# A change to a kernel

A Trainium2 kernel in raw Bass. Each change is traced through the code before it is run; then its result is given, and at the end why.

## The inputs

From the reference program:

~~~python
D_MODEL = 1024
BATCH = 1
SEQ = 256
DEPTH = 2
CHUNK = 64
Q_BLOCK = 128
N_A_LAYERS = DEPTH // 2
N_B_LAYERS = DEPTH - N_A_LAYERS
RWKV_HEAD = 64
RWKV_HEADS = D_MODEL // RWKV_HEAD
DECAY_LORA = 64
ICLR_LORA = 64
GATE_LORA = 160
LNX_EPS = 64e-5
MLA_HEADS = 16
QK_NOPE = 64
QK_ROPE = 32
V_HEAD = 64
Q_LORA = 384
KV_LORA = 256
ROPE_THETA = 10000.0
NEG_INF = -1e30
D_FF = 2816
CONV_W = 3
NORM_EPS = 1e-6
ROPE_THETA_2 = 500000.0
ROPE_FRACTION = 4
N_MIXERS = 2
DIFF_HEAD_DIM = 64
DIFF_HEADS = D_MODEL // (2 * DIFF_HEAD_DIM)
DIFF_V_DIM = 2 * DIFF_HEAD_DIM
DSA_HEAD_DIM = 64
DSA_HEADS = D_MODEL // DSA_HEAD_DIM
DSA_Q_RANK = D_MODEL // 4
IDX_HEADS = 8
IDX_DIM = 64
TOPK_MAX = 256
D_FF_2 = 4 * D_MODEL
N_DIFF_LAYERS = (DEPTH + 1) // 2
N_DSA_LAYERS = DEPTH // 2
_drawn_inputs = setup_inputs
def setup_inputs(seed=0):
    out = dict(first_inputs(seed))
    for name, value in second_inputs(seed + 1).items():
        if name != "x":
            out[name + "_2"] = value
    return out
def setup_inputs(seed=0):
    import zlib
    import numpy as np
    out = dict(_drawn_inputs(seed))
    spreads = {}
    factors = {'ffn_conv_b': 4.873,
     'a_w1': 6.473,
     'a_w2': 6.807,
     'norm_mix_2': 4.338,
     'norm_mlp_2': 3.507,
     'diff_q_norm_2': 8.0,
     'diff_k_norm_2': 8.0,
     'diff_lam_q1_2': 4.913,
     'diff_lam_k1_2': 8.0,
     'diff_subln_2': 5.899,
     'dsa_cq_norm_2': 7.153,
     'dsa_q_norm_2': 8.0,
     'dsa_k_norm_2': 8.0}
    for name, (base, spread) in spreads.items():
        noise = np.random.default_rng([zlib.crc32(name.encode()), seed]).standard_normal(out[name].shape)
        drawn = base * np.exp(spread * noise) if base else spread * noise
        out[name] = __import__('jax').numpy.asarray(drawn.astype(out[name].dtype))
    for name, factor in factors.items():
        out[name] = (out[name] * factor).astype(out[name].dtype)
    return out
~~~

## The kernel

This version passes the check below. Parts that the changes do not touch are left out, as marked.

~~~python
from contextlib import ExitStack
import math
import numpy as np
import concourse.bass as bass
from concourse import mybir
F32 = mybir.dt.float32
F32R = mybir.dt.float32r
I32 = mybir.dt.int32
ALU = mybir.AluOpType
ACT = mybir.ActivationFunctionType
AX_X = mybir.AxisListType.X
P = 128
T = 256
NT = T // P
D = 1024
KT = D // P
# ... lines 17 to 56 left out
def program(nc, d, out_d):
# ... lines 58 to 61 left out
    with ctx:
        place = {}
        free = [nc.sbuf_base + -nc.sbuf_base % 32]
        def sb(name, shape, dt=F32):
            place[name] = free[0]
            free[0] += 4 * math.prod(shape[1:]) + (-4 * math.prod(shape[1:])) % 32
            return nc.alloc_sbuf_tensor_at(name, shape, dt, offset=place[name])
        def over(name, base, at, shape, dt=F32R):
            return nc.alloc_sbuf_tensor_at(name, shape, dt, offset=place[base] + 4 * at)
        def sem(name):
            return ctx.enter_context(nc.semaphore(name))
        ps = ctx.enter_context(nc.psum_tensor("ps", [P, 8, 512], F32))
# ... lines 74 to 79 stand in the diff
        rows = sb("rows", [P, NROW])
        con = sb("con", [P, NCON])
        masks = sb("masks", [P, len(MASKS), P])
        posi = sb("posi", [P, NT], I32)
# ... lines 84 to 91 stand in the diff
        Bl = over("Bl", "arena", 12288, [P, 2, 2048])
        hTl = over("hTl", "arena", 16384, [P, KT, T])
# ... lines 94 to 99 stand in the diff
            return col(name, 0 if name == "sub" else k)
        def colx(name, k):
            return cols[:, bass.ds(COL[name][0] + k, 1)]
        def row(name):
            a, n = ROW[name]
            return rows[:, a:a + n]
# ... lines 106 to 109 left out
        def mask(name):
            return masks[:, MASKS.index(name), :].bitcast(I32)
        class Carve:
            def __init__(self, at=0):
                self.at = at
            def __call__(self, n):
                a = self.at
                self.at += n
                assert self.at <= NAR, self.at
                return arena[:, a:a + n]
# ... lines 120 to 132 left out
        ht_rdy = sem("ht_rdy")
# ... lines 134 to 145 left out
        m_rdy = sem("m_rdy")
        mg_rdy = sem("mg_rdy")
        msd_rdy = sem("msd_rdy")
        x_done = sem("x_done")
        f1_rdy = sem("f1_rdy")
# ... lines 151 to 156 stand in the diff
               "sq", "rkp",
               "lc", "kkn",
               "exp",
               "ops", "clr",
               "ksum", "kroot", "kinv", "kall",
# ... lines 162 to 260 left out
        LATE = {"n1": 1, "n2": 2, "n3": 3, "nm0": 0, "nm1": 0}
        XN = {n: i for i, n in enumerate([n for n in TI if n not in ("o1", "o3", *LATE)])}
# ... lines 263 to 267 left out
        def x_at(mi, t, half=1):
            return 4 * mi + 2 * t + half + 1
        INST = ["ffn0", "ffn1", "mlp0", "mlp1"]
# ... lines 271 to 286 left out
        for w, n in [("wo0", 2), ("ffn0", 11), ("wo1", 2), ("ffn1", 11), ("din", 6), ("wo2", 2),
                     ("mlp0", 8), ("sin", 5), ("wo3", 2), ("mlp1", 8)]:
            for c in range(n):
                SPLIT[a_at[w] + c] = len(SPLIT)
                a_last[a_at[w] + c] = (al_rdy, 2 * len(SPLIT))
                if w in INST:
                    a_free += [(f1_rdy, 2 * (G0[w] + c) + half + 1) for half in range(2)]
# ... lines 294 to 303 left out
        S0 = {w: 2 * SPLIT[a_at[w]] for w in INST}
# ... lines 305 to 307 left out
        def b_used_at(w, ch, half):
            return ch * 2 + (2 * G0[w] - INST.index(w) + half + 1)
# ... lines 310 to 343 left out
        hflat = hT[:, :, :].rearrange("p k t -> p (k t)")
        xnflat = xn[:, :, :].rearrange("p t n -> p (t n)")
        eQ = xnflat
# ... lines 347 to 359 left out
        Sst = xn[:, 1, :].rearrange("p (k v) -> p k v", k=KT)
# ... lines 361 to 364 left out
        for pool in ([kT_, rT, zs], [Lc, kkb, R[0]]):
            bufs = [r[:, 512 * i:512 * i + 512] for r in pool for i in range(4)]
            n = len(lanes)
            names = ["No", "rb", "ak", "rk", "E", "M", "MT", "M2T"]
            lane = dict(zip(names, bufs))
            lane["ua"], lane["ub"] = bufs[8][:, 0:256], bufs[8][:, 256:512]
            lane["masked"] = pool[0]
# ... lines 372 to 381 stand in the diff
        c.at = 6528
        m_down = c(576).rearrange("p (t n) -> p t n", t=2)
        at_ckvn = c.at
        m_ckvn = c(512).rearrange("p (t n) -> p t n", t=2)
        at_ckvT = c.at
# ... lines 387 to 398 left out
        ringAl = over("ringAl", "ringA", 0, [P, 2, 4096])[:, :, :]
        kvuf, kvul = ringB[:, 0, :], over("kvul", "ringB", 0, [P, 4096])[:, :]
        h2h, h2l = over("h2h", "ringB", 4096, [P, KT, T]), over("h2l", "ringB", 6144, [P, KT, T])
        kvdh = over("kvdh", "arena", 0, [P, 2304])[:, :]
        qdh = over("qdh", "arena", 3072, [P, 3072])[:, :]
        kvuh = [over("kvuh%d" % k, "arena", a, [P, 2048])[:, :] for k, a in enumerate((18432, 14080))]
        quh = [over("quh%d" % k, "arena", a, [P, 2304])[:, :] for k, a in enumerate((3072, 16128))]
        ckvTh, ckvTl = (over("ckvTh", "arena", at_ckvT, [P, 2, T]),
                        over("ckvTl", "arena", at_ckvn, [P, 2, T]))
        cqTh, cqTl = (over("cqTh", "arena", at_cqT, [P, 3, T]), over("cqTl", "arena", at_cqn, [P, 3, T]))
# ... lines 409 to 449 left out
        def soft(r):
            if isinstance(r, tuple):
# ... lines 452 to 468 left out
        BANKS = {"sb": (0, 1), "sn": (0, 1), "sk": (2, 3), "M": (0,), "MT": (1,), "M2T": (1,),
# ... lines 470 to 472 left out
        for pair in range(4):
            us = (2 * pair, 2 * pair + 1)
            ORDER += [(u, name, "v") for u in us for name in ("sb", "sn")]
# ... lines 476 to 494 left out
        def _(sp):
# ... lines 496 to 505 left out
            def ffn_loads(w, gate_up):
                n = INST.index(w)
                a0, g0 = a_at[w], G0[w]
                def load_a(ch, par=None):
                    par = ch if par is None else par
                    ap = (a0 + par) % 2
                    if isinstance(ch, int):
# ... lines 513 to 529 left out
                def step(ch, par):
                    bp = (g0 + par) % 2
                    if isinstance(ch, int) and ch < 2:
# ... lines 533 to 536 left out
                    else:
                        load_a(ch, par)
                        sp.wait_ge(bl_rdy, ch * 2 + (2 * g0 - 2))
# ... lines 540 to 548 left out
                    if w == "mlp0" and isinstance(ch, int) and ch == 1:
# ... lines 550 to 590 left out
        def _(pe):
# ... lines 592 to 594 left out
            def turn16(name):
                if name in ("o1", "o3"):
                    pe.wait_ge(pre["ov"], {"o1": 16, "o3": 40}[name])
                for t in range(NT):
                    if name in XN:
                        pe.wait_ge(xn_rdy, 2 * XN[name] + t + 1)
                    for k in range(KT):
                        o = (k % 2) * T + t * P
                        dst = ps[:, tbank(name, k // 2), o:o + P]
                        if name in LATE:
# ... lines 605 to 614 left out
                        else:
                            last = nc.tensor.transpose(dst, xn[:, t, k * P:(k + 1) * P], ident)
# ... lines 617 to 642 left out
            def split_slot(a, banks, name=None, done=None, between=None):
                n = A[a][0][2]
                for half in range(2):
                    ks = range(4 * half, 4 * half + 4)
                    pe.wait_ge(ah_rdy, 2 * SPLIT[a] + half + 1)
                    def product(t, left, right, start=False, stop=False, ready=None, ks=ks):
                        for k in ks:
                            if ready is not None and name and t == 0 and k % 2 == 0:
# ... lines 651 to 655 left out
                    if done is m_rdy and half == 1:
                        pe.wait_ge(al_rdy, 2 * SPLIT[a] + half + 1)
                        for t in range(NT):
                            product(t, hTh, Ah)
                            product(t, hTl, Ah)
                            product(t, hTh, Al, stop=True).then_inc(m_rdy, 1)
                        continue
                    if name and half == 0:
                        for k in ks:
                            for t in range(NT):
                                product(t, hTh, Ah, start=True, ready=ha_rdy, ks=[k])
                        pe.wait_ge(al_rdy, 2 * SPLIT[a] + 1)
                        for t in range(NT):
                            product(t, hTh, Al)
                        for t in range(NT):
                            last = product(t, hTl, Ah, ready=hv_rdy)
                    else:
                        for t in range(NT):
                            product(t, hTh, Ah, start=True, ready=ha_rdy)
                        for t in range(NT):
                            product(t, hTl, Ah, ready=hv_rdy)
                        pe.wait_ge(al_rdy, 2 * SPLIT[a] + half + 1)
                        for t in range(NT):
                            last = product(t, hTh, Al, stop=True)
                            if half == 1 and done is not None:
                                last.then_inc(done, 1)
                    if half == 0 or done is None:
                        last.then_inc(a_used, 1)
                    if half == 0 and between is not None:
# ... lines 685 to 695 left out
            def ffn(w, nf):
                n = INST.index(w)
                g0 = G0[w]
                def first_of_all():
                    pe.wait_ge(ah_rdy, S0[w] + 1)
                    pe.wait_ge(al_rdy, S0[w] + 1)
                    for k in range(KT):
                        if k % 2 == 0:
                            pe.wait_ge(ha_rdy, 4 * TI[n_in] + k // 2 + 1)
                        for part in (Ah, Al):
                            for j in range(2):
                                mm(ps[:, j, 0:T], part[:, 0, k * T + j * P:k * T + j * P + P],
                                   hTh[:, k, :], start=(part is Ah and k == 0), stop=False)
                    for k in range(KT):
                        if k % 2 == 0:
                            pe.wait_ge(hv_rdy, 4 * TI[n_in] + k // 2 + 1)
                        for j in range(2):
                            last = mm(ps[:, j, 0:T], Ah[:, 0, k * T + j * P:k * T + j * P + P],
                                      hTl[:, k, :], start=False, stop=(k == KT - 1))
                    last.then_inc(f1_rdy, 1)
                def first(ch, half):
# ... lines 717 to 736 stand in the diff
                    pe.wait_ge(h_rdy, ch * 2 + (2 * g0 + half + 1))
                    if first_one and MI[w]:
                        pe.wait_ge(x_done, x_at(MI[w] - 1, 1))
                    for t in range(NT):
                        for f in range(nf):
# ... lines 742 to 757 left out
                def step(ch, par):
                    if isinstance(ch, int) and ch == 0:
# ... lines 760 to 787 left out
            def key_sums():
                pe.wait_ge(wk["sq"], 1)
                for k in range(KT):
                    a0 = CON["sel"][0] + 14 - 2 * k
                    last = mm(ps[0:H, 0, 0:T], con[:, a0:a0 + H], xnflat[:, k * T:(k + 1) * T],
# ... lines 793 to 906 left out
            BEFORE = {"M": ("sb",), "M2T": ("MT",), "rhs": ("sk", "M"), "y0": ("M2T",),
# ... lines 908 to 914 left out
            for u, name, _e in ORDER:
# ... lines 916 to 921 left out
                elif name == "sb" and u >= 2:
# ... lines 923 to 935 left out
                elif name in ("sb", "sk", "sn"):
                    for s, k, p0 in hs:
# ... lines 938 to 944 left out
                        elif name == "sb":
# ... lines 946 to 1031 left out
            def up(j0, w, cols_, hi, lo, wh, wl, n):
                for left, right, rdy in ((hi, wh, None), (lo, wh, dn["tl"]), (hi, wl, dn["lo"])):
                    if rdy is not None:
                        pe.wait_ge(rdy, n[0] if rdy is dn["tl"] else n[1])
# ... lines 1036 to 1120 left out
            down(1, 2, Q_LORA, hTh, hTl, ha_rdy, hv_rdy)
            pe.wait_ge(dn["hi"], 4)
            pe.wait_ge(dn["th"], 1)
            for s in range(2):
                up(J["kvu"][0] + 4 * s, 512, [1024 * s, 1024 * s + 512], ckvTh, ckvTl, kvuh,
# ... lines 1126 to 1129 left out
            for s in range(2):
# ... lines 1131 to 1133 left out
                up(J["qu"][0] + 4 * s, 384, [0, 384], cqTh, cqTl, wh, wl, (2, 5 + s))
# ... lines 1135 to 1168 left out
            def value_part(half, left, right, first=False, last=None):
                a = a_at["din"] + 5
                for t in range(NT):
                    if first and t == 1:
                        pe.wait_ge(job_out, last_job(V5[1]) + 1)
                    for k in range(4 * half, 4 * half + 4):
                        o = (k % 4) * 512
                        ins = mm(ps[:, V5[t], :], left[:, k, t * P:(t + 1) * P],
                                 right[:, half, o:o + 512], start=(first and k == 0),
                                 stop=(last is job_rdy and k == KT - 1))
                    if last is job_rdy:
                        ins.then_inc(job_rdy, 1)
                if last is a_used:
                    ins.then_inc(a_used, 1)
            def values(part):
                n = 2 * SPLIT[a_at["din"] + 5] + 1
                if part == 0:
                    pe.wait_ge(ah_rdy, n + 1)
                    value_part(1, hTh, Ah)
                elif part == 1:
                    value_part(1, hTl, Ah)
                else:
                    pe.wait_ge(al_rdy, n + 1)
                    value_part(1, hTh, Al, last=job_rdy)
# ... lines 1193 to 1200 left out
            value_part(0, hTh, Ah, first=True)
            value_part(0, hTl, Ah)
# ... lines 1203 to 1206 left out
            value_part(0, hTh, Al, last=a_used)
# ... lines 1208 to 1275 left out
        def _(act):
            chain = [0]
            A_ = nc.scalar.activation
# ... lines 1279 to 1284 left out
            def root(name, out, in_, n, e):
                act.wait_ge(ss_rdy, SD[name] + 1)
                if e is None:
                    ins = A_(out, in_, ACT.Sqrt, scale=1.0 / n)
                else:
                    ins = A_(out, in_, ACT.Sqrt, bias=e, scale=1.0 / n)
                ins.then_inc(sd_rdy, 1)
            primed = [56]
            def prime(func):
                A_(st[:, primed[0]:primed[0] + 1], eps, func)
                primed[0] += 1
            def norm(name):
                n = NI[name]
                for t in range(NT):
                    if n:
                        act.wait_ge(x_done, x_at(n - 1, t))
                    else:
                        act.wait_ge(x_in, 16)
                    link(A_(xn[:, t, :], x[:, t, :], ACT.Square, accum_out=st[:, t:t + 1]))
                    A_(st[:, 2 + t:3 + t], st[:, t:t + 1], ACT.Sqrt, bias=eps, scale=1.0 / D
                       ).then_inc(rms_rdy, 1)
# ... lines 1306 to 1312 stand in the diff
                if LATE[name]:
                    link(ins)
                    A_(st[:, 2:4], st[:, 0:2], ACT.Sqrt, bias=eps, scale=1.0 / D).then_inc(rms_rdy, 2)
            def scaled(dst, p, t):
                return A_(dst, p, ACT.Copy, scale=st[:, 4 + t:5 + t])
            def turned(name, gain, gain2=None):
                n = TI[name]
                for k in range(4, 8):
                    act.wait_ge(tp_rdy, 4 * n + k // 2 + 1)
                    src = ps[:, tbank(name, k // 2), (k % 2) * T:(k % 2) * T + T]
                    if gain2:
                        A_(hT2[:, k, :], src, ACT.Copy, scale=col(gain2, k))
                    if gain:
                        A_(hT[:, k, :], src, ACT.Copy, scale=col(gain, k)).then_inc(ha_rdy, 1)
                    else:
                        nc.scalar.copy(hT[:, k, :], src).then_inc(ha_rdy, 1)
            def head_root(name, i):
                root(name, st[:, 192 + 32 * i:224 + 32 * i], st[:, 128 + 32 * i:160 + 32 * i], HD, eps)
            def res_root(mi):
                for t in range(NT):
                    m = ps[:, 2 * t:2 * t + 2, :].rearrange("p b n -> p (b n)")
                    if mi in MG:
                        act.wait_ge(mg_rdy, 2 * MG[mi] + t + 1)
                        link(A_(m, m, ACT.Square, accum_out=st[:, 8 + t:9 + t]))
                    else:
                        act.wait_ge(m_rdy, 2 * mi + t + 1)
                        link(A_(xn[:, t, :], m, ACT.Square, accum_out=st[:, 8 + t:9 + t]))
                    A_(st[:, 10 + t:11 + t], st[:, 8 + t:9 + t], ACT.Sqrt, bias=eps, scale=1.0 / D
                       ).then_inc(msd_rdy, 1)
            def job(j, *copies, b=None):
                act.wait_ge(job_rdy, j + 1)
                for f in copies:
                    last = f(ps[:, bank(j) if b is None else b, :])
                last.then_inc(job_out, 1)
            def turned_split(name, gain=None):
                n = TI[name]
                for b in range(4):
                    act.wait_ge(tp_rdy, 4 * n + b + 1)
                    if gain is None:
                        last = nc.scalar.copy(hTh[:, 2 * b:2 * b + 2, :].rearrange("p k t -> p (k t)"),
                                              ps[:, tbank(name, b), :])
                    for k in (2 * b, 2 * b + 1) if gain else ():
                        last = A_(hTh[:, k, :], ps[:, tbank(name, b), (k % 2) * T:(k % 2) * T + T],
                                  ACT.Copy, scale=gcol(gain, k))
                    last.then_inc(ha_rdy, 1)
            def round_slot(a, half):
# ... lines 1359 to 1362 left out
                nc.scalar.copy(k_half(Ah[:, half, :], a, 0), k_half(ringA[:, a % 2, :], a, half)
                               ).then_inc(ah_rdy, 1)
            def round_a(w, ch, par, half):
                a0, g0 = a_at[w], G0[w]
                ap = (a0 + par) % 2
                act.wait_ge(a_loaded[ap], ch * 16 + (32 * ((a0 + par) // 2 + 1) - 16 * par))
                if not isinstance(ch, int) or ch >= 1:
                    act.wait_ge(f1_rdy, ch * 2 + (2 * g0 + half - 1))
                nc.scalar.copy(a_split(w, Ah, half), a_half(w, ap, half)).then_inc(ah_rdy, 1)
            def round_b(w, ch, par, half):
                g0 = G0[w]
                bp, n = (g0 + par) % 2, b_len(w)
                act.wait_ge(b_loaded[bp], ch * 16 + (32 * ((g0 + par) // 2 + 1) - 16 * par))
                if not isinstance(ch, int) or ch >= 1:
                    act.wait_ge(b_used, b_used_at(w, ch + -1, half))
                nc.scalar.copy(Bh[:, half, 0:n], ringB[:, bp, half * n:(half + 1) * n]
                               ).then_inc(bh_rdy, 1)
            def ffn_start(w, half):
                act.wait_ge(*a_free[S0[w] + half - 2])
                round_a(w, 0, 0, half)
            def ffn(w, gelu, then=None):
                g0 = G0[w]
                round_b(w, 0, 0, 0)
                def step(ch, par):
# ... lines 1387 to 1392 stand in the diff
                            round_slot(a_at[then], 0)
                        if gelu:
# ... lines 1395 to 1408 stand in the diff
                            round_b(w, ch + 1, 1 - par, 0)
                chunk_walk(act, w, step)
            def aside(n, b, *copies):
                act.wait_ge(pre["sm"], n)
                for f in copies:
                    last = f(ps[:, b, :])
                last.then_inc(pre["sme"], 1)
            def turned_queries(put, qz, gain, n):
                act.wait_ge(pre["gt"], 1)
                act.wait_ge(qz_rdy, n)
                for s in range(4):
                    put(s, *[lambda p, i=i: A_(
# ... lines 1421 to 1424 left out
            def turned_keys(j):
                for s in range(4):
                    job(j + s, lambda p: nc.scalar.copy(
                        KT8[:, 2 * s:2 * s + 2, :].rearrange("p k t -> p (k t)"), p))
            def feature_copies(j, dst):
                for s in range(4):
                    o = dst[:, 512 * s:512 * s + 512]
                    job(j + s, lambda p, o=o: nc.scalar.copy(o, p))
            def v_copies(j, half):
                for t in range(NT):
                    o = vtok[:, t * D + half * 512:t * D + half * 512 + 512]
                    job(j + t, lambda p, o=o: nc.scalar.copy(o, p))
# ... lines 1437 to 1441 left out
            job(j, lambda p: A_(lT[0:LORA, 0:T], p[0:LORA, 0:T], ACT.Tanh),
                lambda p: nc.scalar.copy(lT[0:LORA, T:2 * T], p[0:LORA, T:2 * T]))
            job(j + 1, lambda p: A_(sigg[:, 0:T], p[:, 0:T], ACT.Sigmoid),
                lambda p: A_(sigg[0:GLORA - P, T:2 * T], p[0:GLORA - P, T:2 * T], ACT.Sigmoid))
            act.wait_ge(wk["ang"], 1)
            A_(cs2[:, :, :, :], cs2[:, :, :, :], ACT.Sin).then_inc(wk["cs"], 1)
            feature_copies(J["k"][0], kT_)
            j = J["wz"][0]
            for dst, bias in ((zs, "w0"), (aT, "a0")):
                for s in range(4):
                    job(j, *[lambda p, q=q: A_(fm(dst)[:, 2 * s + q, :], p[:, q * T:(q + 1) * T],
# ... lines 1453 to 1457 left out
            A_(kinv[0:H, :], ps[0:H, 0, 0:T], ACT.Sqrt).then_inc(wk["kroot"], 1)
            def r_copy(s):
                job(J["r"][0] + s, lambda p: nc.scalar.copy(rT[:, 512 * s:512 * s + 512], p))
            def v_copy(j, half, t):
                o = vtok[:, t * D + half * 512:t * D + half * 512 + 512]
                job(j + t, lambda p: nc.scalar.copy(o, p))
            heads_ps = ps[:, 0:4, :].rearrange("p b n -> p (b n)").rearrange(
                "p (i k n) -> p k i n", i=2, k=KT)
            def even_blocks(ch):
                act.wait_ge(wk["nsn"], ch + 1)
                for b in range(4):
                    r = slice(32 * b, 32 * b + 32)
                    last = nc.scalar.copy(nblk[r].rearrange("p (k i) n -> p k i n", i=2),
                                          heads_ps[r, :, :, 32 * b:32 * b + BLK])
                last.then_inc(wk["neven"], 1)
            def rows_copy(ch):
                if ch:
                    act.wait_ge(wk["nsol"], ch)
                for b, widths in enumerate(COLUMNS):
                    act.wait_ge(wk["nrep"], 4 * ch + b + 1)
                    n = H * sum(widths)
                    nc.scalar.copy(nrep[:, 512 * b:512 * b + n], ps[:, b, 0:n]
# ... lines 1480 to 1482 left out
            A_(eQ, zs, ACT.Exp).then_inc(wk["exp"], 1)
            act.wait_ge(wk["k2d"], 1)
            A_(eN, Lc, ACT.Exp, scale=-1.0).then_inc(wk["exp"], 1)
# ... lines 1486 to 1488 left out
            A_(AR[:, :, :, 1, :], Lc.rearrange("p (k c t) -> p k c t", c=2, t=P), ACT.Exp
               ).then_inc(wk["exp"], 1)
            A_(cl, cl, ACT.Exp).then_inc(wk["exp"], 1)
# ... lines 1492 to 1499 left out
            job(J["bonus"][0], lambda p: nc.scalar.copy(bon, p[:, 0:32]))
            j = J["bk"][0]
            for m in range(2):
                for s in range(2):
                    o = btk[:, m, s * 512:(s + 1) * 512]
                    job(j, lambda p, o=o: nc.scalar.copy(o, p))
                    j += 1
            for u, name, e in ORDER:
# ... lines 1508 to 1512 left out
                if name == "rhs":
                    for i in range(2):
                        last = nc.scalar.copy(L["R"][:, i * P:(i + 1) * P],
                                              ps[:, lane_bank(u, name, i), 0:P])
                elif name == "y0":
                    last = nc.scalar.copy(L["u0"], ps[:, lane_bank(u, name), 0:T])
                elif name == "Y":
                    for i in range(2):
                        o = ch * D + hs[i][1] * P
                        last = nc.scalar.copy(ytok[:, o:o + P], ps[:, lane_bank(u, name, i), 0:P])
                else:
                    last = nc.scalar.copy(L[name], ps[:, lane_bank(u, name), :])
# ... lines 1525 to 1545 left out
            def round_m(i, rdy, n):
                act.wait_ge(rdy, n)
                nc.scalar.copy(MW[i][0], MW[i][1]).then_inc(dn["hi"], 1)
            act.wait_ge(f1_rdy, 2 * (G0["ffn0"] + NCH["ffn0"]))
# ... lines 1550 to 1552 left out
            def attend(layer, softs):
                s_, pr, pT = soft(softs)
                diff = layer == 1
                per = 2 if diff else 1
                u0, h0 = 16 * layer, [0, 16, 24][layer]
                def turned_p(h):
                    act.wait_ge(pre["pt"], h0 + h + 1)
                    nc.scalar.copy(pT[:, (h0 + h) % 2, :], ps[:, turn_bank(h0, h, diff), 0:384]
                                   ).then_inc(pre["pte"], 1)
                def squares(h):
                    act.wait_ge(pre["ov"], h0 + h + 1)
                    for t in range(NT):
                        o = (8 * t + h) * P
                        ins = A_(d_sq[:, o:o + P], xn[:, t, h * P:(h + 1) * P], ACT.Square,
                                 accum_out=st[:, 24 + 8 * t + h:25 + 8 * t + h])
                    return ins
                for u in range(16):
                    if not diff and u in (3, 7):
                        round_slot(a_at["wo%d" % (layer + 1)], u // 4)
# ... lines 1572 to 1575 left out
                    A_(pr[:, i, 0:P], s_[:, (u0 + u) % 3, 0:P], ACT.Exp, bias=nm[:, 0:1],
                       scale=-1.0, accum_out=sm[:, 0:1])
                    A_(pr[:, i, P:384], s_[:, (u0 + u) % 3, P:384], ACT.Exp, bias=nm[:, 1:2],
                       scale=-1.0, accum_out=sm[:, 1:2]).then_inc(pre["e"], 1)
# ... lines 1580 to 1598 left out
            for b in range(4):
                act.wait_ge(tp_rdy, 4 * TI["n1"] + b + 1)
                for k in (2 * b, 2 * b + 1):
                    last = A_(h2h[:, k, :], ps[:, tbank("n1", b), (k % 2) * T:(k % 2) * T + T],
# ... lines 1603 to 1606 left out
            act.wait_ge(rs_rdy, LATE["n1"])
# ... lines 1608 to 1613 left out
            def latent(n, b0, dst, gain, kts):
                act.wait_ge(dn["turn"], n)
                for k in range(kts):
                    last = A_(dst[:, k, :], ps[:, b0 + k // 2, (k % 2) * T:(k % 2) * T + T], ACT.Copy,
# ... lines 1618 to 1665 left out
            act.wait_ge(rs_rdy, LATE["n2"])
# ... lines 1667 to 1671 left out
            for s in range(5):
# ... lines 1673 to 1678 left out
                elif s == 4:
                    act.wait_ge(pre["src2"], 1)
                    A_(d_lam[:, 2:4], d_lam[:, 0:2], ACT.Exp).then_inc(pre["osd"], 1)
# ... lines 1682 to 1692 left out
            A_(st[:, 40:56], st[:, 24:40], ACT.Sqrt, bias=eps, scale=0.5 / HD).then_inc(pre["osd"], 1)
# ... lines 1694 to 1707 left out
            act.wait_ge(rs_rdy, LATE["n3"])
# ... lines 1709 to 1725 left out
            for t in range(NT):
                job(J["uqx"][0] + t, lambda p: nc.scalar.copy(s_qi[:, t, :], p))
            for q in range(2):
                for t in range(NT):
                    job(J["uqq"][0] + 2 * q + t,
                        lambda p: nc.scalar.copy(s_q[:, t, q * 512:(q + 1) * 512], p))
            head_root("sq", 0)
            for s in range(2):
                aside(2 + s, s, lambda p: nc.scalar.copy(
                    s_QIT[:, 2 * s:2 * s + 2, :].rearrange("p h t -> p (h t)"), p))
            aside(4, 2, lambda p: nc.scalar.copy(s_KIT, p[:, 0:T]))
            round_slot(sin + 3, 0)
            sin_out(2)
            for i in range(IDX_H):
# ... lines 1740 to 1742 left out
                A_(s_ixr[:, i % 2, :], ps[:, i % 3, 0:384], ACT.Relu).then_inc(pre["ixr"], 1)
            round_slot(sin + 3, 1)
            round_slot(sin + 4, 0)
            for t in range(NT):
                last = A_(s_sq[:, 2048 + t * 1024:3072 + t * 1024], s_k[:, t, :], ACT.Square)
# ... lines 1748 to 1764 left out
        def _(pool):
# ... lines 1766 to 1788 left out
            def rest_slot(a, half):
# ... lines 1790 to 1792 left out
                G.tensor_tensor(k_half(Al[:, half, :], a, 0), k_half(ringA[:, a % 2, :], a, half),
                                k_half(Ah[:, half, :], a, 0).bitcast(F32), ALU.subtract
# ... lines 1795 to 1809 left out
            G.memset(xn[:, 1, :], 0.0).then_inc(st_zero, 1)
# ... lines 1811 to 1828 left out
        def _(dve):
# ... lines 1830 to 1835 left out
            def late_scale(name):
                dve.wait_ge(rms_rdy, 2 * NI[name] + 2)
                if LATE[name]:
# ... lines 1839 to 1842 left out
            def norm(name, tiles=range(NT)):
                for t in () if name in LATE else tiles:
# ... lines 1845 to 1848 left out
            def turned(name, gain, gain2=None):
                n = TI[name]
                for k in range(4):
# ... lines 1852 to 1855 left out
                    if gain:
                        ins = V.tensor_scalar(hT[:, k, :], src, col(gain, k), None, ALU.mult)
                    else:
                        ins = V.tensor_copy(hT[:, k, :], src)
# ... lines 1860 to 1862 left out
            def res_norm(mi, gain, following):
                dve.wait_ge(rows_in, 16)
                for t in range(NT):
                    dve.wait_ge(msd_rdy, 2 * mi + t + 1)
                    link(V.reciprocal(st[:, 12 + t:13 + t], st[:, 10 + t:11 + t]))
                    link(V.scalar_tensor_tensor(xn[:, t, :], mview(t), st[:, 12 + t:13 + t], row(gain),
# ... lines 1869 to 1871 left out
                    V.tensor_tensor(x[:, t, :], x[:, t, :], xn[:, t, :], ALU.add).then_inc(x_done, 2)
                dve.wait_ge(x_done, x_at(mi, 1))
            def res_late(mi, gain):
                dve.wait_ge(rows_in, 16)
                for t in range(NT):
                    dve.wait_ge(m_rdy, 2 * mi + t + 1)
                    V.tensor_tensor(xn[:, t, :], mview(t), row(gain), ALU.mult).then_inc(mg_rdy, 1)
                dve.wait_ge(mg_rdy, 2 * MG[mi] + 2)
                for t in range(NT):
                    dve.wait_ge(msd_rdy, 2 * mi + t + 1)
                    link(V.reciprocal(st[:, 12 + t:13 + t], st[:, 10 + t:11 + t]))
                    for o0, o1 in ((0, D),) if t == 0 else ((0, 512), (512, D)):
                        V.scalar_tensor_tensor(x[:, t, o0:o1], xn[:, t, o0:o1], st[:, 12 + t:13 + t],
# ... lines 1885 to 1901 left out
            def turned_split(name, gain=None):
                n = TI[name]
                for b in range(4):
                    dve.wait_ge(ha_rdy, 4 * n + b + 1)
                    if gain is None:
                        last = V.tensor_tensor(
                            hTl[:, 2 * b:2 * b + 2, :].rearrange("p k t -> p (k t)"),
                            ps[:, tbank(name, b), :],
                            hTh[:, 2 * b:2 * b + 2, :].rearrange("p k t -> p (k t)").bitcast(F32),
                            ALU.subtract)
                    for k in (2 * b, 2 * b + 1) if gain else ():
                        last = V.scalar_tensor_tensor(
                            hTl[:, k, :], ps[:, tbank(name, b), (k % 2) * T:(k % 2) * T + T],
                            gcol(gain, k), hTh[:, k, :].bitcast(F32), ALU.mult, ALU.subtract)
                    last.then_inc(hv_rdy, 1)
            def rest_slot(a, half):
                dve.wait_ge(ah_rdy, 2 * SPLIT[a] + half + 1)
                V.tensor_tensor(k_half(Al[:, half, :], a, 0), k_half(ringA[:, a % 2, :], a, half),
                                k_half(Ah[:, half, :], a, 0).bitcast(F32), ALU.subtract
                                ).then_inc(al_rdy, 1)
            def rest_a(w, ch, par, half):
                dve.wait_ge(ah_rdy, ch * 2 + (S0[w] + half + 1))
                V.tensor_tensor(a_split(w, Al, half), a_half(w, (a_at[w] + par) % 2, half),
                                a_split(w, Ah, half).bitcast(F32), ALU.subtract).then_inc(al_rdy, 1)
# ... lines 1926 to 1928 left out
                V.tensor_tensor(Bl[:, half, 0:n], ringB[:, (G0[w] + par) % 2, half * n:(half + 1) * n],
                                Bh[:, half, 0:n].bitcast(F32), ALU.subtract).then_inc(bl_rdy, 1)
            def ffn_start(w, half):
                rest_a(w, 0, 0, half)
            def ffn(w, layer=None, then=None):
# ... lines 1934 to 1946 stand in the diff
                    V.scalar_tensor_tensor(o[:, 1:T], gate[:, 0:T - 1], colx(cw, f + F), o[:, 1:T],
                                           ALU.mult, ALU.add).then_inc(wk["cv"], 1)
                    dve.wait_ge(wk["cv"], n + 1)
                    V.scalar_tensor_tensor(o[:, 2:T], gate[:, 0:T - 2], colx(cw, f), o[:, 2:T],
                                           ALU.mult, ALU.add).then_inc(gc_rdy, 1)
                def step(ch, par):
                    last = isinstance(ch, int) and ch == NCH[w] - 1
                    for half in range(2):
                        if last and half and then is not None:
                            rest_slot(a_at[then], 0)
                        if layer is not None:
                            conv(ch, half)
                        if not last:
# ... lines 1960 to 1976 stand in the diff
                            dve.wait_ge(b_used, b_used_at(w, ch + -1, half))
                        dve.wait_ge(ht_rdy, m)
                        V.tensor_copy(hidh[:, half, 0:wid], ht[:, 0:wid]).then_inc(ht_rdy, 1)
                        dve.wait_ge(ht_rdy, m + 1)
                        V.tensor_tensor(hidl[:, half, 0:wid], ht[:, 0:wid],
                                        hidh[:, half, 0:wid].bitcast(F32), ALU.subtract
                                        ).then_inc(h_rdy, 1)
# ... lines 1984 to 1994 left out
            V.tensor_scalar(xf[:, :, 0:1], hT[:, :, 0:1], -1.0, None, ALU.mult)
            link(V.tensor_tensor(xf[:, :, 1:T], hT[:, :, 0:T - 1], hT[:, :, 1:T], ALU.subtract))
            for n_, (i, buf) in enumerate(MIXES):
                if n_ == 5:
                    dve.wait_ge(job_rdy, J["lora"][0] + 1)
                for k in range(KT):
                    last = V.scalar_tensor_tensor(fm(buf)[:, k, :], xf[:, k, :],
                                                  col("mu", 8 * i + k), hT[:, k, :],
# ... lines 2003 to 2030 left out
            for s in range(4):
# ... lines 2032 to 2037 left out
                last = V.tensor_tensor(xnflat[:, o], kkb[:, o], kkb[:, o], ALU.mult)
# ... lines 2039 to 2101 left out
            def r_products(s):
                dve.wait_ge(job_out, J["r"][0] + s + 1)
                for k in (2 * s, 2 * s + 1):
                    last = V.scalar_tensor_tensor(hT[:, k, :], fm(rT)[:, k, :], col("r_k", k),
# ... lines 2106 to 2133 left out
            def group_norm(t, part, o0=0, o1=D, x1=xn[:, 0, :], sd="lnx0"):
# ... lines 2135 to 2161 left out
            for u, name, e in ORDER:
# ... lines 2163 to 2166 left out
                if name == "sb":
# ... lines 2168 to 2177 left out
                elif name in ("sb", "sn"):
                    dst, m, o = ("rb", "incl", 0) if name == "sb" else ("No", "olow", T)
# ... lines 2180 to 2221 left out
            V.tensor_tensor(xn[:, 0, :], yt[:, 0, :], mview(0), ALU.mult).then_inc(xn_rdy, 1)
# ... lines 2223 to 2225 left out
            V.tensor_tensor(xn[:, 1, :], yt[:, 1, :], mview(1), ALU.mult).then_inc(xn_rdy, 1)
# ... lines 2227 to 2243 left out
            def attend(layer, dv, softs, scale, add):
# ... lines 2245 to 2256 left out
                def combine(h):
# ... lines 2258 to 2260 left out
                    sums = st[:, 96 + 2 * u:100 + 2 * u]
# ... lines 2262 to 2628 left out
~~~

## The check

Each version is built for the chip and then run in the instruction-level simulator with its race detector on. The run must end, and the outputs must be finite and agree with the reference within bounds. A version can fail by a data race, a semaphore race, a deadlock, NaN or inf, wrong values, a read of memory that it has not written, or a refusal by the build. The simulator fills memory that was never written with NaN and refuses most reads of bytes that still belong to an earlier tile.

## Change 1, to the kernel above

~~~diff
--- before.py
+++ after.py
@@ -74,6 +74,8 @@
         ringA = sb("ringA", [P, 2, 4096])
         ringB = sb("ringB", [P, 2, 4096])
         x = sb("x", [P, NT, D])
+        NAR = 21632
+        arena = sb("arena", [P, NAR])
         hT = sb("hT", [P, KT, T])
         xn = sb("xn", [P, NT, D])
         cols = sb("cols", [P, NCOL])
@@ -84,8 +86,6 @@
         cs2 = sb("cs2", [P, 2, NT, 8])
         st = sb("st", [P, 256])
         gt = sb("gt", [P, 4 * 64])
-        NAR = 21632
-        arena = sb("arena", [P, NAR])
         Ah = over("Ah", "arena", 0, [P, 2, 2048])
         Al = over("Al", "arena", 4096, [P, 2, 2048])
         Bh = over("Bh", "arena", 8192, [P, 2, 2048])
@@ -94,6 +94,7 @@
         hidh = over("hidh", "arena", 18432, [P, 2, 512])
         hidl = over("hidl", "arena", 19456, [P, 2, 512])
         hTh = over("hTh", "hT", 0, [P, KT, T])
+        hTx = over("hTx", "arena", 16384, [P, 2, NAR - 16384])
         def col(name, k):
             return cols[:, COL[name][0] + k:COL[name][0] + k + 1]
         def gcol(name, k):
@@ -151,6 +152,8 @@
         gc_rdy = sem("gc_rdy")
         ge_rdy = sem("ge_rdy")
         h_rdy = sem("h_rdy")
+        hs_rdy = sem("hs_rdy")
+        lo_rdy = sem("lo_rdy")
         xs_rdy = sem("xs_rdy")
         wk = {n: sem("wk_" + n) for n in
               ["ang", "cs",
@@ -372,10 +375,12 @@
             for i, r in enumerate(["R", "u0", "u1"]):
                 lane[r] = lo2[:, n * 768 + i * 256:n * 768 + i * 256 + 256]
             lanes.append(lane)
+        hsum = xnflat[:, 512:1024].rearrange("p (j t) -> p j t", j=2)
+        gup = xnflat[:, 1536:2048].rearrange("p (j t) -> p j t", j=2)
         ht = xnflat[:, 0:512]
         gc = xnflat[:, 512:1024].rearrange("p (g n) -> p g n", g=2)
         ge = xnflat[:, 1024:1536].rearrange("p (g n) -> p g n", g=2)
-        rl = xnflat[:, 512:1536].rearrange("p (g n) -> p g n", g=2)
+        junk = xnflat[:, 1024:2048]
         c = Carve()
         m_q = c(3072).rearrange("p (t h n) -> p t h n", t=2, h=H)
         m_soft = arena[:, 8192:8192 + 3456]
@@ -717,20 +722,18 @@
                     if not isinstance(ch, int) or g0 + ch >= 1:
                         pe.wait_ge(h_rdy, ch * 2 + (2 * g0 + half - 1))
                     for j in range(2):
-                        o = ps[:, 4 + half, j * T:(j + 1) * T]
+                        o = ps[:, 4 + 2 * half + j, :]
                         if j == 0:
                             pe.wait_ge(ah_rdy, ch * 2 + (S0[w] + half + 1))
                         for k in range(KT):
-                            mm(o, Ah[:, half, k * T + j * P:k * T + j * P + P], hTh[:, k, :],
-                               start=(k == 0), stop=False)
-                        for k in range(KT):
-                            mm(o, Ah[:, half, k * T + j * P:k * T + j * P + P], hTl[:, k, :],
-                               start=False, stop=False)
+                            mm(o.rearrange("p (i t) -> p i t", i=2),
+                               Ah[:, half, k * T + j * P:k * T + j * P + P],
+                               hTx[:, :, k * T:(k + 1) * T], start=(k == 0), stop=False)
                         if j == 0:
                             pe.wait_ge(al_rdy, ch * 2 + (S0[w] + half + 1))
                         for k in range(KT):
-                            last = mm(o, Al[:, half, k * T + j * P:k * T + j * P + P], hTh[:, k, :],
-                                      start=False, stop=(k == KT - 1))
+                            last = mm(o[:, T:2 * T], Al[:, half, k * T + j * P:k * T + j * P + P],
+                                      hTh[:, k, :], start=False, stop=(k == KT - 1))
                     last.then_inc(f1_rdy, 1)
                 def second(ch, half, first_one=False, last_one=False):
                     pe.wait_ge(bl_rdy, ch * 2 + (2 * g0 + half + 1))
@@ -1306,7 +1309,8 @@
             def late_norm(name):
                 for t in range(NT):
                     act.wait_ge(x_done, x_at(NI[name] - 1, t))
-                    ins = A_(xn[:, t, :], x[:, t, :], ACT.Square, accum_out=st[:, t:t + 1])
+                    ins = A_(xn[:, t, :] if LATE[name] else junk, x[:, t, :], ACT.Square,
+                             accum_out=st[:, t:t + 1])
                     if LATE[name] == 0:
                         ins.then_inc(rms_rdy, 1)
                         act.wait_ge(rms_rdy, 2 * NI[name] + t + 1)
@@ -1387,6 +1391,13 @@
                     last = isinstance(ch, int) and ch == NCH[w] - 1
                     for half in range(2):
                         n = ch * 2 + (2 * g0 + half + 1)
+                        start = isinstance(ch, int) and ch + half == 0
+                        if not start or not gelu:
+                            act.wait_ge(f1_rdy, n)
+                            if not start:
+                                act.wait_ge(h_rdy, n - 1)
+                            nc.scalar.copy(gup if gelu else hsum, ps[:, 0:2, 0:T] if start else
+                                           ps[:, 4 + 2 * half:6 + 2 * half, 0:T]).then_inc(lo_rdy, 1)
                         if not last:
                             round_a(w, ch + 1, 1 - par, half)
                         if last and half and then is not None:
@@ -1395,14 +1406,6 @@
                             act.wait_ge(gc_rdy, n)
                             A_(ge[:, half, :], gc[:, half, :], ACT.Gelu_apprx_tanh
                                ).then_inc(ge_rdy, 1)
-                        else:
-                            act.wait_ge(f1_rdy, n)
-                            act.wait_ge(h_rdy, n + -2)
-                            if isinstance(ch, int) and ch + half == 0:
-                                A_(rl[:, 0, :].rearrange("p (j t) -> p j t", j=2), ps[:, 0:2, 0:T],
-                                   ACT.Relu).then_inc(ge_rdy, 1)
-                            else:
-                                A_(rl[:, half, :], ps[:, 4 + half, :], ACT.Relu).then_inc(ge_rdy, 1)
                         if half == 0:
                             round_b(w, ch, par, 1)
                         elif not last:
@@ -1934,13 +1937,24 @@
                 g0 = G0[w]
                 F = DFF // P
                 rest_b(w, 0, 0, 0)
+                def lo_at(ch, half):
+                    return ch * 2 + (2 * g0 + half + 1 - min(INST.index(w) + (layer is not None), 2))
+                def sums(ch, half, out):
+                    dve.wait_ge(lo_rdy, lo_at(ch, half))
+                    b = 4 + 2 * half
+                    n = ch * 2 + (2 * g0 + half - INST.index(w))
+                    V.tensor_tensor(out, ps[:, b:b + 2, T:2 * T], out, ALU.add).then_inc(hs_rdy, 1)
+                    dve.wait_ge(hs_rdy, n)
                 def conv(ch, half):
                     cw, cb = "conv_w%d" % layer, "conv_b%d" % layer
                     f = ch * 2 + half
                     start = isinstance(ch, int) and ch + half == 0
-                    gate, o = ps[:, 0 if start else 4 + half, 0:T], gc[:, half, :]
+                    gate, o = ps[:, 0, 0:T] if start else gup[:, 0, :], gc[:, half, :]
                     n = ch * 4 + (4 * g0 + 2 * half + 1)
-                    dve.wait_ge(f1_rdy, ch * 2 + (2 * g0 + half + 1))
+                    if start:
+                        dve.wait_ge(f1_rdy, 2 * g0 + 1)
+                    else:
+                        sums(ch, half, gup)
                     V.tensor_scalar(o, gate, colx(cw, f + 2 * F), colx(cb, f), ALU.mult, ALU.add
                                     ).then_inc(wk["cv"], 1)
                     dve.wait_ge(wk["cv"], n)
@@ -1960,17 +1974,22 @@
                             rest_a(w, ch + 1, 1 - par, half)
                         n = ch * 2 + (2 * g0 + half + 1)
                         m = ch * 4 + (4 * g0 + 2 * half + 1)
-                        dve.wait_ge(ge_rdy, n)
+                        start = isinstance(ch, int) and ch + half == 0
+                        if layer is not None:
+                            dve.wait_ge(ge_rdy, n)
                         if not isinstance(ch, int) or n >= 2:
                             dve.wait_ge(h_rdy, n + -1)
                         if layer is None:
                             wid = 2 * T
-                            V.tensor_tensor(ht, rl[:, half, :], rl[:, half, :], ALU.mult
-                                            ).then_inc(ht_rdy, 1)
+                            if start:
+                                dve.wait_ge(lo_rdy, lo_at(0, 0))
+                            else:
+                                sums(ch, half, hsum)
+                            V.scalar_tensor_tensor(ht.rearrange("p (j t) -> p j t", j=2), hsum, 0.0, hsum,
+                                                   ALU.max, ALU.mult).then_inc(ht_rdy, 1)
                         else:
                             wid = T
-                            start = isinstance(ch, int) and ch + half == 0
-                            up = ps[:, 1, 0:T] if start else ps[:, 4 + half, T:2 * T]
+                            up = ps[:, 1, 0:T] if start else gup[:, 1, :]
                             V.tensor_tensor(ht[:, 0:T], ge[:, half, :], up, ALU.mult
                                             ).then_inc(ht_rdy, 1)
                         if not isinstance(ch, int) or ch >= 1:
~~~

### Trace

1. The hunks, in order.
   - `arena` moves ahead of `hT`; total size is unchanged.
   - New view `hTx`, based at arena element 16384.
   - New semaphores `hs_rdy` and `lo_rdy`.
   - New views `hsum`, `gup` and `junk` in `xn`; `rl` goes.
   - PE `first`: one bank per (half, j), banks 4 to 7, with a two-block moving operand.
   - `late_norm`: for `LATE` 0 the square goes to `junk`.
   - ACT `ffn.step`: a copy of the low half into `gup` or `hsum`, and the Relu block is removed.
   - DVE: `lo_at`, `sums`, and `conv`/`step` reading the new views.

2. Does `hTx` reach `hTl` and `hTh`? Its row is NAR - 16384 = 5248 elements, so block 0 starts at arena 16384, which is `hTl`. Block 1 starts at 16384 + 5248 = 21632 = NAR. The arena takes 86528 bytes, which is 2704 x 32, so no padding follows and block 1 starts exactly at `hT`, i.e. `hTh`. Slices stay below 2048 in each block, so `hidh` at 18432 is not named. The step of 5248 stays within one partition, which is how the Trainium skill's SBUF page says a later dimension is walked, and the step fits 16 bits. The addresses close.

3. Who writes those bytes? ACT writes `hTh` and DVE writes `hTl`, both F32R views, as `hTx` is by default. `first_of_all` waits `ha_rdy` and `hv_rdy` for every k on PE before `first` runs. The order is there, though the bytes are never written under the name `hTx`. The printed lines show no check that goes by name.

4. PSUM products. `o` is a full bank: columns 0:T receive Ah·hTl and T:2T receive Ah·hTh. The k=0 matmul starts all 512 columns, then Al·hTh accumulates on `o[:, T:2 * T]`. Adding both halves gives the earlier three-term sum. N is 512 fp32, exactly one bank. Columns 0:T never get `stop`; the Trainium skill's PSUM page states that `last_mm` has no observable effect.

5. Bank reuse. Half 0 uses banks 4 and 5; half 1 uses 6 and 7. `mview`-style results take banks 0 to 3. Earlier transposes anywhere in 4 to 7 have been read once `hv_rdy` is complete. `first(ch, half)` waits `h_rdy` 2ch+2g0+half-1, i.e. n-2, the previous user of the same half. That value follows DVE's read of T:2T, which follows `lo_rdy` from ACT's read of 0:T. ACT and DVE reads of one bank are serial too, since `sums` waits `lo_rdy` first. No collision follows.

6. Counts of `lo_rdy`. ffn0 skips its start: 21 increments; ffn1 the same, total 42; mlp0 and mlp1 have 16 each. `lo_at`:
   - ffn0 (0,1): 2 - 1 = 1.
   - ffn0 (5,0): 11 - 1 = 10; ten copies have been made.
   - ffn1 (0,1), g0 = 11: 24 - 2 = 22.
   - mlp0 (0,0), g0 = 22: 45 - 2 = 43.
   - mlp1 (0,0), g0 = 30: 61 - 2 = 59, after 58.
   - mlp1 last (7,1): 76 - 2 = 74 = 42 + 32.

   All agree.

7. Counts of `hs_rdy`. Every instance skips its start: 21, 21, 15, 15. The target is 2ch + 2g0 + half - index: ffn0 first 1; ffn1 first 22; mlp0 (0,1) 43; mlp1 (0,1) 61 - 3 = 58, after 57. Each equals the increment just issued, so DVE waits for its own add before reading `gup` or `hsum`.

8. Reuse of `gup` and `hsum`. Each is a single buffer. ACT overwrites for n after `act.wait_ge(h_rdy, n - 1)`; `h_rdy` n-1 ends the chain conv or max, then `ht`, then `hidl`. The prior reads are done. The start of an mlp has no `h_rdy` wait, but it waits `f1_rdy`, behind all of the norm and the transposes.

9. Can the earlier wait on ACT deadlock? `round_a(ch+1, half)` now sits behind h n-1. DVE's h n-1 needs `lo`/`ge` n-1 and `b_used` of chunk ch-1. The B roundings for chunk ch-1 and the A roundings for chunk ch were issued on ACT at least one half earlier. `first(ch, half)` needs `ah_rdy` from ACT step ch-1. Every dependency points backwards; PE's exact step order is partly left out. The old gelu wait on `gc_rdy` n already implied h n-1, because DVE is in order.

10. Expression form: `n - 1` on a loop value, where older lines write `n + -1`. Whether subtraction on such a value is accepted is not shown. It remains a doubt, not a finding.

11. `junk` is `xn[:, 1, :]`. At t=0, `late_norm` itself waits only `x_done` for tile 0. Could DVE still use `xn[:, 1, :]` for tile 1? In `res_norm` and `res_late` it would, by that wait alone: the former writes it at t=1 and the latter reads it there. Which residual precedes `nm0` and `nm1` decides this. Those two follow wo2 and wo3 of the second model. Its scaled norm inputs include `norm_mix_2` and `norm_mlp_2`, with no post-norm gain among them, which suggests a plain add from PSUM. The helper and its calls fall in the left-out lines, so no race is shown. The attention outputs in `xn` were transposed by PE before `m_rdy`. The two squares into one `junk` are separated by the `rms_rdy` self-wait.

12. Values and operands. `(hsum max 0) * hsum` is relu squared. Each DVE instruction has at most one PSUM input. `hsum` (512:1024) is apart from `ht` (0:512) and from `junk`. In ffn, `gc`, `ge`, `ht` and `gup` fill four disjoint quarters of 512. `ge_rdy` is no longer used in mlp, and both its incrementer and its waiter are gone there. Later writes of `xn` wait for `m_rdy`, after every read.

13. Weighing. Layout, counts and bank hand-offs close by number. The residual doubts are `junk` against tile 1 of the residual, the fresh name `hTx`, and `n - 1`. The riskiest new access is the matmul read through `hTx`, closed by block 1 starting at 21632 = NAR and by the `hv_rdy` waits in `first_of_all`. A pass is the likelier forecast.

Verdict before the run: it passes the check (chance of passing: 69 in 100).

### Result

The version read memory that it had not written, or went out of bounds.

~~~text
RuntimeError: Attempt to read data for sbuf tensor hTx_71 (id: 28) accessed memory that's potentially conflicting with
  - hTl_67 (line 70, 
~~~

## Trying a fix

The message, cut after its first entry, refuses a read through `hTx_71` (id 28) because bytes of it still belong to `hTl_67`; line 70 is the allocation inside `over`. `turned_split` writes the low part through `hTl` on DVE and the high part through `hTh` on ACT. The new operand `hTx[:, :, k * T:(k + 1) * T]` in `first` reads arena 16384 + kT and 21632 + kT: the right, finished bytes, but under a name that never wrote them. Step 3 saw the fresh name and dismissed it. The change's `hTx = over(...)` line sets it off. A repair has to make writer and reader one tensor, for `hTh` as well as `hTl`. Making both names views of `hTx` does so for every printed and left-out writer, moves no address, and keeps the two-block matmul.

~~~diff
--- before.py
+++ after.py
@@ -91,9 +91,9 @@
         Bh = over("Bh", "arena", 8192, [P, 2, 2048])
         Bl = over("Bl", "arena", 12288, [P, 2, 2048])
-        hTl = over("hTl", "arena", 16384, [P, KT, T])
         hidh = over("hidh", "arena", 18432, [P, 2, 512])
         hidl = over("hidl", "arena", 19456, [P, 2, 512])
-        hTh = over("hTh", "hT", 0, [P, KT, T])
         hTx = over("hTx", "arena", 16384, [P, 2, NAR - 16384])
+        hTl = hTx[:, 0, 0:KT * T].rearrange("p (k t) -> p k t", k=KT)
+        hTh = hTx[:, 1, 0:KT * T].rearrange("p (k t) -> p k t", k=KT)
         def col(name, k):
             return cols[:, COL[name][0] + k:COL[name][0] + k + 1]
~~~

Both parts are now written and read as `hTx`, at the same addresses, with unchanged semaphores and space, so the refusal should go. Slicing, `rearrange` and `bitcast` work on such views elsewhere. Risks remain: the check may judge the whole span between the blocks, where `hidh` and `hidl` lie; the first fault may have hidden a race on `junk` against the residual's tile 1, or an objection to columns 0:T never receiving `stop`. A pass is moderately likely. Chance of passing: 66 in 100.

The patched version passed the check.

The run confirms that one tensor for writer and reader ends the refusal, and that the whole of the changed program then passes; the patched version was not run on a chip. It does not show whether `hTl` alone would have been enough, since both names were changed together. The patch only quiets the check: addresses, instructions and waits are as before. It gives up no overlap and no part of the change.

## Why change 1 failed

The deciding rule is the check's own: it "refuses most reads of bytes that still belong to an earlier tile". Before the change, the matmuls in `first` read `hTl[:, k, :]` and `hTh[:, k, :]`, the names through which the parts were written, so the overlaps with `arena` and `hT` did no harm there.

A chip would likely read the right data: the addresses coincide, and PE has waited on `ha_rdy` and `hv_rdy`. No chip run is shown.

The trace in hindsight. Step 3 went wrong. It reached the fact, "the bytes are never written under the name `hTx`", then dropped it with "The printed lines show no check that goes by name." The check's own description prints one. Each `over(...)` calls `alloc_sbuf_tensor_at`, so `hTl` and `hTx` were two tensors. Setting the old matmuls' operands beside the new `hTx` operand would have settled it before the run.

Step 13 repeated the error: it closed the read on block 1's address and the `hv_rdy` waits, which establish place and order but not ownership.

The recounts hold: 86528 bytes for the arena, 42 `lo_rdy` increments before mlp0, and the `hs_rdy` targets 1, 22, 43 and 58. The doubts of steps 10 and 11 came to nothing under the check: the patched version leaves `n - 1` and `junk` untouched, and it passed.

To carry over. When a change adds an overlapping SBUF allocation and reads through it, see that the latest write of every byte read went through that same tensor (or a slice of it); matching addresses and semaphore waits do not satisfy this simulator's ownership check.
